# A change to a kernel

A Trainium2 kernel in Tile for eight cores. Each change is traced through the code before it is run; then its result is given, and at the end why.

## The inputs

From the reference program:

~~~python
D_MODEL = 1024
BATCH = 1
SEQ = 256
DEPTH = 2
N_MIXERS = 2
WINDOWS = (128, 512, 2048)
DILATIONS = (1, 4, 16)
N_GROUPS = len(WINDOWS)
N_HEADS = 16
HEAD_DIM = D_MODEL // N_HEADS
ROPE_THETA = 10000.0
POOL_SIZES = (2, 4, 8, 16)
N_POOL_GROUPS = len(POOL_SIZES)
POOL_CH = D_MODEL // N_POOL_GROUPS
D_FF = ((8 * D_MODEL // 3 + 255) // 256) * 256
N_EXPERTS = 8
TOP_K = 2
D_FF_EXPERT = 7 * D_MODEL // 2
MOE_BLOCK = 256
RMS_EPS = 1e-6
MASK_VALUE = -1e30
kernel_name = 'hybrid_dilated_attn_pool_moe_trunk'
_drawn_inputs = setup_float32
def setup_float32(seed: int = 0) -> dict:
    key = jax.random.key(0)
    ks = jax.random.split(key, 16)
    n_even = (DEPTH + 1) // 2
    n_odd = DEPTH // 2
    f32 = jnp.float32
    def nrm(k, shape, fan_in):
        return jax.random.normal(k, shape, f32) * (fan_in ** -0.5)
    def gain(k, shape):
        return 1.0 + 0.1 * jax.random.normal(k, shape, f32)
    return {
        'x': jax.random.normal(ks[0], (BATCH, SEQ, D_MODEL), f32),
        'mix_norm': gain(ks[1], (DEPTH, D_MODEL)),
        'ffn_norm': gain(ks[2], (DEPTH, D_MODEL)),
        'attn_w_qkv': nrm(ks[3], (n_even, D_MODEL, N_GROUPS * 3 * D_MODEL), D_MODEL),
        'attn_w_o': nrm(ks[4], (n_even, D_MODEL, D_MODEL), D_MODEL),
        'pool_w': nrm(ks[5], (n_odd, N_POOL_GROUPS, POOL_CH, POOL_CH), POOL_CH),
        'pool_scale': gain(ks[6], (n_odd, D_MODEL)),
        'dense_w_gate': nrm(ks[7], (n_even, D_MODEL, D_FF), D_MODEL),
        'dense_w_up': nrm(ks[8], (n_even, D_MODEL, D_FF), D_MODEL),
        'dense_w_down': nrm(ks[9], (n_even, D_FF, D_MODEL), D_FF),
        'moe_router': nrm(ks[10], (n_odd, D_MODEL, N_EXPERTS), D_MODEL),
        'moe_w_gate': nrm(ks[11], (n_odd, N_EXPERTS, D_MODEL, D_FF_EXPERT), D_MODEL),
        'moe_w_up': nrm(ks[12], (n_odd, N_EXPERTS, D_MODEL, D_FF_EXPERT), D_MODEL),
        'moe_w_down': nrm(ks[13], (n_odd, N_EXPERTS, D_FF_EXPERT, D_MODEL), D_FF_EXPERT),
        'final_norm': gain(ks[14], (D_MODEL,)),
    }
def setup_float32(seed=0):
    import zlib
    import numpy as np
    out = dict(_drawn_inputs(seed))
    spreads = {}
    factors = {}
    for name, (base, spread) in spreads.items():
        noise = np.random.default_rng([zlib.crc32(name.encode()), seed]).standard_normal(out[name].shape)
        drawn = base * np.exp(spread * noise) if base else spread * noise
        out[name] = __import__('jax').numpy.asarray(drawn.astype(out[name].dtype))
    for name, factor in factors.items():
        out[name] = (out[name] * factor).astype(out[name].dtype)
    return out
def setup_inputs():
    return {k: jnp.asarray(v).astype(jnp.bfloat16) for k, v in setup_float32(0).items()}
~~~

## The kernel

This version passes the check below.

~~~python
import numpy as np
import ml_dtypes
import concourse.bass as bass
from concourse import mybir
from concourse.libnrt import CoreAddress, get_dma_mask_from_physical, logical_to_physical_core_id
BF = mybir.dt.bfloat16
F32 = mybir.dt.float32
ACTF = mybir.ActivationFunctionType
OP = mybir.AluOpType
CORES = ("core_a", "core_b", "hbm")
GROUP = [list(range(8))]
P = 128
SEQ = 256
EPS = 1e-6
CAP = 80
XTRA = 256 - CAP
XH = XTRA // 2
TL = 48
BIG = 1024.0
NEG = -1e30
POOLS = (2, 4, 8, 16)
def input_shard_spec():
    return {
        "attn_w_o": (None, CORES, None),
        "dense_w_gate": (None, None, CORES),
        "dense_w_up": (None, None, CORES),
        "dense_w_down": (None, CORES, None),
        "moe_w_gate": (None, CORES, None, None),
        "moe_w_up": (None, CORES, None, None),
        "moe_w_down": (None, CORES, None, None),
    }
def _tables():
    pool = np.zeros((8, TL, 4, 32), np.float32)
    for r in range(8):
        src = 32 * r - 16 + np.arange(TL)[:, None]
        dst = 32 * r + np.arange(32)[None, :]
        for g, w in enumerate(POOLS):
            cnt = np.minimum(dst + 1, w).astype(np.float32)
            a = ((src >= 0) & (src <= dst) & (dst - src < w)) / cnt
            pool[r, :, g] = a - (src == dst)
    pool = pool.reshape(8, TL, 128).astype(ml_dtypes.bfloat16)
    inv = 10000.0 ** (-np.arange(0, 64, 2, dtype=np.float32) / 64)
    ang = np.arange(SEQ, dtype=np.float32)[None, :] * inv[:, None]
    trig = np.concatenate([np.cos(ang), np.sin(ang)], axis=1).astype(np.float32)
    hi = trig.astype(ml_dtypes.bfloat16)
    lo = (trig - hi.astype(np.float32)).astype(ml_dtypes.bfloat16)
    return pool, np.concatenate([hi, lo], axis=0)
def kernel(tc, ins, outs):
    nc = tc.nc
    out = outs[0]
    tpool, ttrig = _tables()
    cpool = nc.inline_tensor(tpool, name="tabpool")
    ctrig = nc.inline_tensor(ttrig, name="tabtrig")
    def raw(a):
        return a.ins if hasattr(a, "ins") and not isinstance(a.ins, (list, tuple)) else a
    def dep(a, b):
        tc.add_manual_dep(
            raw(a), raw(b).name,
            mybir.DependencyInfo(mybir.DependencyClass.Sync, mybir.DependencyReason.DATA),
            reason="order",
        )
    with (
        tc.sbuf_pool(name="sb", bufs=1) as sb,
        tc.sbuf_pool(name="t4", bufs=3) as t4,
        tc.sbuf_pool(name="t6", bufs=2) as t6,
        tc.sbuf_pool(name="wstream", bufs=26) as wsp,
        tc.sbuf_pool(name="work", bufs=2) as wk,
        tc.psum_pool(name="ps1", bufs=6) as ps1,
        tc.psum_pool(name="psr", bufs=1) as psr,
    ):
        def one(shape, dt=F32):
            return ps1.tile(shape, dt, name="one")
        def warm(n, src):
            jt = one([P, 512])
            for _ in range(n):
                nc.tensor.matmul(jt[:], src[:, 0:P], src, start=True, stop=True)
        def w3(n):
            return wk.tile([P, 768], F32, name="w3", bufs=3)[:, 0:n]
        def b3(n):
            return wk.tile([P, 768], BF, name="b3", bufs=8)[:, 0:n]
        def half(nm):
            return sb.tile([P, SEQ], BF, name=nm)
        stream = []
        def load(dst, src, depth=5):
            d = nc.sync.dma_start(out=dst, in_=src)
            if depth and len(stream) >= depth:
                dep(d, stream[-depth])
            stream.append(d)
            return d
        nc.scalar.preload_act_table_set("natural_log_exp_and_others")
        wz = sb.tile([P, 512], BF, name="wz")
        nc.vector.memset(wz[:], 0.0)
        warm(6, wz[:])
        x_tok = t4.tile([P, 2, 1024], BF, name="t4")
        xsrc = ins["x"][0].rearrange("(b p) d -> p b d", p=P)
        nc.scalar.dma_start(out=x_tok[:, 0, :], in_=xsrc[:, 0, :])
        nc.scalar.dma_start(out=x_tok[:, 1, :], in_=xsrc[:, 1, :])
        vec = sb.tile([40, P], BF, name="vec")
        nc.sync.dma_start(out=vec[0:16, :], in_=ins["mix_norm"][:, :].rearrange("l (k p) -> (l k) p", p=P))
        trig = sb.tile([64, 512], BF, name="trig")
        nc.sync.dma_start(out=trig[:], in_=ctrig[:, :])
        pid = nc.sync.partition_id()
        wqkv = sb.tile([P, 9, 8, P], BF, name="big")
        wsrc = ins["attn_w_qkv"][0].rearrange("(k p) (u c) -> p k u c", p=P, u=9)
        k32 = sb.tile([P, 512], F32, name="k32")
        xl = sb.tile([TL, 1024], BF, name="xl")
        poolA = sb.tile([TL, 128], BF, name="poolA")
        rt8 = sb.tile([8, 1024], BF, name="rt8")
        psrow = sb.tile([1, 1024], BF, name="psrow")
        order = [0, 1, 3, 4, 6, 7, 2, 5, 8]
        for slot, u in enumerate(order):
            load(wqkv[:, slot], wsrc[:, :, u, bass.ds(pid * P, P)], depth=0)
            if slot == 4:
                load(vec[16:32, :], ins["ffn_norm"][:, :].rearrange("l (k p) -> (l k) p", p=P), depth=0)
                load(vec[32:40, :], ins["final_norm"][:].rearrange("(k p) -> k p", p=P), depth=0)
            if slot == 5:
                load(xl[0:16, :], ins["x"][0][bass.ds((pid * 32 + 240) % 256, 16), :], depth=0)
                load(xl[16:48, :], ins["x"][0][bass.ds(pid * 32, 32), :], depth=0)
            if slot == 6:
                load(poolA[:], cpool[bass.ds(pid, 1)].rearrange("o p c -> (o p) c"), depth=0)
                load(rt8[:], ins["moe_router"][0].rearrange("(k p) e -> k (p e)", p=P), depth=0)
            if slot == 7:
                load(psrow[:], ins["pool_scale"][0].unsqueeze(0), depth=0)
        def wchunk():
            return wsp.tile([P, 2048], BF, name="wch")
        wo = wchunk()[:, 0:1024]
        load(wo, ins["attn_w_o"][0])
        wgu = []
        for nm in ("dense_w_gate", "dense_w_up"):
            parts = []
            for kk in range(2):
                a = wchunk()[:, 0:1408].rearrange("p (k c) -> p k c", k=4)
                load(a, ins[nm][0].rearrange("(k p) c -> p k c", p=P)[:, 4 * kk:4 * kk + 4, :])
                parts.append(a)
            wgu.append(parts)
        wd01 = wchunk()[:].rearrange("p (k c) -> p k c", k=2)
        wd2 = wchunk()
        dsr = ins["dense_w_down"][0]
        load(wd01[:, 0], dsr[0:128])
        load(wd01[:, 1], dsr[128:256])
        load(wd2[0:96, 0:1024], dsr[256:352])
        wd = [wd01[:, 0, :], wd01[:, 1, :], wd2[:, 0:1024]]
        pw = wchunk()[:].rearrange("p (k c) -> p k c", k=8)
        psrc = ins["pool_w"][0].rearrange("g (k p) c -> p (g k) c", p=P)
        for q in range(2):
            load(pw[:, 4 * q:4 * q + 4], psrc[:, 4 * q:4 * q + 4])
        gsrc = ins["moe_w_gate"][0, 0].rearrange("(k p) f -> p k f", p=P)
        usrc = ins["moe_w_up"][0, 0].rearrange("(k p) f -> p k f", p=P)
        dsrc = ins["moe_w_down"][0, 0].rearrange("(j p) d -> p j d", p=P)
        NCH = 14
        gch, uch, dch = [], [], []
        for c in range(NCH):
            for lst, s in ((gch, gsrc), (uch, usrc)):
                a = wchunk()[:].rearrange("p (k c) -> p k c", k=8)
                for q0, q1 in ((0, 3), (3, 6), (6, 8)):
                    load(a[:, q0:q1], s[:, q0:q1, c * 256:(c + 1) * 256])
                lst.append(a)
        down_plan = [(c, 4, 0, 512) for c in range(0, 28, 4)]
        for n0 in (512, 768):
            down_plan += [(0, 8, n0, 256), (8, 8, n0, 256), (16, 8, n0, 256), (24, 4, n0, 256)]
        down_map = {}
        def load_down(i):
            c0, nj, n0, w = down_plan[i]
            v = wchunk()[:, 0:nj * w].rearrange("p (j d) -> p j d", j=nj)
            step = 1024 // w
            for q in range(0, nj, step):
                load(v[:, q:q + step], dsrc[:, c0 + q:c0 + q + step, n0:n0 + w])
            for j in range(nj):
                down_map[n0, c0 + j] = v[:, j, :]
        ones16 = sb.tile([P, P], BF, name="ones16")
        nc.gpsimd.memset(ones16[:], 1.0)
        ident_t = sb.tile([P, P], BF, name="ident")
        ident = ident_t[:]
        nc.gpsimd.affine_select(out=ident, in_=ones16[:], pattern=[[-1, P]], compare_op=OP.is_equal, fill=0.0, base=0, channel_multiplier=1)
        epst = sb.tile([P, 1], F32, name="epst")
        nc.gpsimd.memset(epst[:], EPS)
        rep64 = sb.tile([64, 4, 32], BF, name="rep64")
        for i in range(2):
            nc.gpsimd.tensor_copy(rep64[32 * i:32 * i + 32], ident_t[32 * i:32 * i + 32, 32 * i:32 * i + 32].unsqueeze(1).to_broadcast([32, 4, 32]))
        rot_t = sb.tile([P, 2, 2, 32], BF, name="rot")
        idv = ident.rearrange("p (h a c) -> p h a c", h=2, a=2)
        nc.gpsimd.tensor_scalar(out=rot_t[:, :, 0, :], in0=idv[:, :, 1, :], scalar1=-1.0, scalar2=None, op0=OP.mult)
        nc.gpsimd.tensor_copy(rot_t[:, :, 1, :], idv[:, :, 0, :])
        rot = rot_t[:].rearrange("p h a c -> p (h a c)")
        onesf = sb.tile([P, P], F32, name="onesf")
        nc.gpsimd.memset(onesf[:], 1.0)
        fp = t6.tile([P, 2, 8, 4, TL], BF, name="fp", bufs=1)
        nc.gpsimd.memset(fp[:, :, 0, :, 0:16], 0.0)
        iot = sb.tile([P, SEQ], F32, name="iot")
        nc.gpsimd.iota(iot[:], pattern=[[1, SEQ]], base=-int(BIG), channel_multiplier=0, allow_small_or_imprecise_dtypes=True)
        mask = sb.tile([P, 3, 2, P], BF, name="mask")
        nc.gpsimd.memset(mask[:], 0.0)
        nc.gpsimd.affine_select(out=mask[:, 0, 0, :], in_=mask[:, 0, 0, :], pattern=[[1, P]], compare_op=OP.is_ge, fill=NEG, base=0, channel_multiplier=-1)
        nc.gpsimd.affine_select(out=mask[:, :, 1, :], in_=mask[:, :, 1, :], pattern=[[0, 3], [-1, P]], compare_op=OP.is_ge, fill=NEG, base=0, channel_multiplier=1)
        tri_t = sb.tile([P, P], BF, name="tri")
        tri = tri_t[:]
        nc.gpsimd.affine_select(out=tri, in_=ones16[:], pattern=[[1, P]], compare_op=OP.is_gt, fill=0.0, base=0, channel_multiplier=-1)
        gv = sb.tile([P, 40], F32, name="gv")
        def gains(a, b):
            pv = one([P, b - a], BF)
            nc.tensor.transpose(pv[:], vec[a:b, :], ident[a:b, a:b])
            nc.vector.tensor_copy(gv[:, a:b], pv[:])
        gains(0, 16)
        def gb(i, n):
            return gv[:, 8 * i:8 * i + 8].unsqueeze(2).to_broadcast([P, 8, n])
        def rstd_from(ss, rows, cols, name):
            v = sb.tile([P, 2], F32, name=name + "v")
            nc.scalar.activation(v[0:rows, 0:cols], ss, ACTF.Ln, scale=1.0 / 1024, bias=epst[0:rows, :])
            r = sb.tile([P, 2], F32, name=name)
            rstd_from.last = nc.scalar.activation(r[0:rows, 0:cols], v[0:rows, 0:cols], ACTF.Exp, scale=-0.5)
            return r
        ss0 = sb.tile([P, 2], F32, name="ss0")
        ssp = sb.tile([P, 2], F32, name="ssp")
        xg = t4.tile([P, 8, SEQ], BF, name="t4")
        pxs = [one([P, 2, SEQ], BF) for _ in range(4)]
        for b in range(2):
            for k in range(8):
                nc.tensor.transpose(pxs[k // 2][:, k % 2, b * P:(b + 1) * P], x_tok[:, b, k * P:(k + 1) * P], ident)
        sqj = w3(512)
        nc.vector.scalar_tensor_tensor(out=sqj, in0=x_tok[:, 0, 0:512], scalar=1.0, in1=x_tok[:, 0, 0:512], op0=OP.mult, op1=OP.mult, accum_out=ssp[:, 0:1])
        nc.vector.scalar_tensor_tensor(out=sqj, in0=x_tok[:, 0, 512:1024], scalar=1.0, in1=x_tok[:, 0, 512:1024], op0=OP.mult, op1=OP.mult, accum_out=ssp[:, 1:2])
        nc.gpsimd.tensor_tensor(out=ss0[:, 0:1], in0=ssp[:, 0:1], in1=ssp[:, 1:2], op=OP.add)
        jk1 = sb.tile([P, 28 * CAP], BF, name="mh")[:, 0:1024]
        nc.scalar.activation(jk1, x_tok[:, 1, :], ACTF.Square, accum_out=ss0[:, 1:2])
        for q in range(4):
            if q < 3:
                nc.vector.tensor_tensor(out=xg[:, 2 * q:2 * q + 2, :], in0=pxs[q][:], in1=gv[:, 2 * q:2 * q + 2].unsqueeze(2).to_broadcast([P, 2, SEQ]), op=OP.mult)
            else:
                for kk in range(2):
                    k = q * 2 + kk
                    nc.scalar.activation(xg[:, k, :], pxs[q][:, kk, :], ACTF.Copy, scale=gv[:, k:k + 1])
        rstd0 = rstd_from(ss0[:], P, 2, "rstd0")
        dgf = w3(256).rearrange("p (b t) -> p b t", b=2)
        nc.vector.tensor_tensor(out=dgf, in0=ident.unsqueeze(1).to_broadcast([P, 2, P]), in1=rstd0[:].unsqueeze(2).to_broadcast([P, 2, P]), op=OP.mult)
        ptrig = one([P, 512])
        nc.tensor.matmul(ptrig[:], rep64[:].rearrange("p a c -> p (a c)"), trig[:], start=True, stop=True)
        strig = w3(512)
        nc.scalar.copy(strig, ptrig[:])
        rb0 = one([P, SEQ])
        def project(i):
            pq = one([P, SEQ])
            for k in range(8):
                nc.tensor.matmul(pq[:], wqkv[:, i, k, :], xg[:, k, :], start=(k == 0), stop=(k == 7))
            return pq
        def rotate(i, pq):
            ab = b3(512).rearrange("p (s t) -> p s t", s=2)
            nc.vector.tensor_tensor(out=ab, in0=pq[:].unsqueeze(1).to_broadcast([P, 2, SEQ]), in1=k32[:].rearrange("p (s t) -> p s t", s=2), op=OP.mult)
            return ab
        def rotate_sum(i, ab):
            pr = one([P, SEQ])
            nc.tensor.matmul(pr[:], ident, ab[:, 0, :], start=True, stop=False)
            nc.tensor.matmul(pr[:], rot, ab[:, 1, :], start=False, stop=True)
            t = half(f"qk{i}")
            nc.scalar.copy(t[:], pr[:])
            return t
        qk = []
        pq = project(0)
        nc.tensor.matmul(rb0[:], onesf[:], dgf.rearrange("p b t -> p (b t)"), start=True, stop=True)
        nc.vector.tensor_tensor(out=k32[:].rearrange("p (s t) -> p s t", s=2), in0=strig.rearrange("p (s t) -> p s t", s=2), in1=rb0[:].unsqueeze(1).to_broadcast([P, 2, SEQ]), op=OP.mult)
        for i in range(6):
            ab = rotate(i, pq)
            if i < 5:
                pq = project(i + 1)
            qk.append(rotate_sum(i, ab))
        for g, n in ((1, 4), (2, 16)):
            bres = sb.tile([n, P], BF, name=f"bres{g}")
            nc.gpsimd.tensor_copy(bres[:].rearrange("r (a c) -> r a c", c=n), ident_t[0:n, 0:n].unsqueeze(1).to_broadcast([n, P // n, n]))
            pm = one([P, P])
            nc.tensor.matmul(pm[:], bres[:], bres[:], start=True, stop=True)
            rm = sb.tile([P, P], BF, name=f"rm{g}")
            nc.vector.tensor_scalar(out=rm[:], in0=pm[:], scalar1=-1.0, scalar2=-NEG, op0=OP.add, op1=OP.mult)
            nc.gpsimd.tensor_tensor(out=mask[:, g], in0=mask[:, g], in1=rm[:].unsqueeze(1).to_broadcast([P, 2, P]), op=OP.add)
        nc.vector.scalar_tensor_tensor(out=tri, in0=ident, scalar=-BIG, in1=tri, op0=OP.mult, op1=OP.add)
        vt = sb.tile([P, 2, 3, P], BF, name="e1")
        def project_v(g):
            pvv = one([P, 2, P])
            for b in range(2):
                for k in range(8):
                    nc.tensor.matmul(pvv[:, b, :], xg[:, k, b * P:(b + 1) * P], wqkv[:, 6 + g, k, :], start=(k == 0), stop=(k == 7))
            nc.vector.tensor_tensor(out=vt[:, :, g, :], in0=pvv[:], in1=rstd0[:].unsqueeze(2).to_broadcast([P, 2, P]), op=OP.mult)
        lsum = sb.tile([P, 4], F32, name="lsum")
        probs = {}
        def scores(b, h):
            w = P * (b + 1)
            S = w3(3 * w).rearrange("p (g k) -> p g k", g=3)
            mx = None
            for gs in (((0, 1, 2),) if b == 0 else ((0, 1), (2,))):
                pS = one([P, len(gs), w])
                for i, g in enumerate(gs):
                    nc.tensor.matmul(pS[:, i, :], qk[2 * g][64 * h:64 * h + 64, b * P:(b + 1) * P], qk[2 * g + 1][64 * h:64 * h + 64, 0:w], start=True, stop=True)
                m2 = wk.tile([P, 1], F32, name="mx", bufs=4)
                mk = mask[:, gs[0]:gs[-1] + 1, 1, :] if b == 0 else mask[:, gs[0]:gs[-1] + 1].rearrange("p g b k -> p g (b k)")
                nc.vector.tensor_tensor_reduce(
                    out=S[:, gs[0]:gs[-1] + 1, :], in0=pS[:], in1=mk, scale=-0.125,
                    scalar=(3e38 if mx is None else mx[:]), op0=OP.add, op1=OP.min, accum_out=m2[:])
                mx = m2
            pr_ = b3(3 * w)
            nc.scalar.activation(pr_, S.rearrange("p g k -> p (g k)"), ACTF.Exp, scale=-1.0, bias=mx[:], accum_out=lsum[:, 2 * b + h:2 * b + h + 1])
            probs[b, h] = pr_
        PTs = {}
        def flip(b, h):
            nb = 3 * (b + 1)
            pT = one([P, nb, P], BF)
            for i in range(nb):
                nc.tensor.transpose(pT[:, i, :], probs[b, h][:, i * P:(i + 1) * P], ident)
            PT = b3(nb * P).rearrange("p (i q) -> p i q", i=nb)
            (nc.vector.tensor_copy if b == 1 else nc.scalar.copy)(PT, pT[:])
            PTs[b, h] = PT
        o_tok = sb.tile([P, 2, P], BF, name="o_tok")
        rl = sb.tile([P, 4], F32, name="rl")
        pos_ = {}
        def attend(b):
            po = one([P, 2, 64])
            nb = 3 * (b + 1)
            for h in range(2):
                for i in range(nb):
                    g, kb = i // (b + 1), i % (b + 1)
                    nc.tensor.matmul(po[:, h, :], PTs[b, h][:, i, :], vt[:, kb, g, h * 64:(h + 1) * 64], start=(i == 0), stop=(i == nb - 1))
            nc.vector.tensor_tensor(out=o_tok[:, b, :].rearrange("p (h c) -> p h c", h=2), in0=po[:], in1=rl[:, 2 * b:2 * b + 2].unsqueeze(2).to_broadcast([P, 2, 64]), op=OP.mult)
        scores(1, 0)
        scores(1, 1)
        project_v(0)
        flip(1, 0)
        scores(0, 0)
        scores(0, 1)
        project_v(1)
        flip(1, 1)
        flip(0, 0)
        flip(0, 1)
        nc.vector.reciprocal(rl[:], lsum[:])
        project_v(2)
        poT = one([P, SEQ], BF)
        oT = half("qk0")
        for b in (1, 0):
            attend(b)
        for b in (1, 0):
            nc.tensor.transpose(poT[:, b * P:(b + 1) * P], o_tok[:, b, :], ident)
        nc.vector.tensor_copy(oT[:], poT[:])
        fpv = fp[:].rearrange("p q s k t -> p q s (k t)")
        def partial_out(lhs, rhs, nk, dst_ident):
            rc = t6.tile([P, 2, 8, 4 * TL], BF, name="rc", bufs=1)
            with tc.collective(replica_groups=GROUP, shared_outs=[rc[:]], sems=2) as cc:
                incs = []
                for q in range(2):
                    for d in range(2):
                        pd = one([P, 2, SEQ])
                        for dd in range(2):
                            for j in range(nk):
                                nc.tensor.matmul(pd[:, dd, :], lhs(j, 4 * q + 2 * d + dd), rhs(j), start=(j == 0), stop=(j == nk - 1))
                        pv4 = pd[:].rearrange("p k (s t) -> p k s t", s=8)
                        o_main = fp[:, q, :, 2 * d:2 * d + 2, 16:48].rearrange("p s k t -> p k s t")
                        o_halo = fp[:, q, 1:8, 2 * d:2 * d + 2, 0:16].rearrange("p s k t -> p k s t")
                        cp = nc.scalar.copy if d == 0 else nc.vector.tensor_copy
                        cp(o_main, pv4)
                        cp(o_halo, pv4[:, :, 0:7, 16:32])
                    incs.append(cc.remote_dma_broadcast_einops(rc[:, q], fpv[:, q], remote_sem=cc.sems[q], rearrange="R p S f -> S p R f"))
                for q in range(2):
                    cc.wait_inc(cc.sems[q], incs[q], acquire=[rc[:, q]])
            warm(5, fp[:, 1].rearrange("p s k t -> p (s k t)")[:, 0:512])
            for q in range(2):
                for r in range(8):
                    nc.tensor.matmul(resq[q][:].rearrange("p k t -> p (k t)"), dst_ident, rc[:, q, r, :], start=False, stop=(r == 7), skip_group_check=True)
        gains(0, 40)
        resq = [psr.tile([P, 4, TL], F32, name=f"res{q}") for q in range(2)]
        for k in range(8):
            nc.tensor.matmul(resq[k // 4][:, k % 4, :], xl[:, k * P:(k + 1) * P], ident[0:TL, 0:TL], start=(k % 4 == 0), stop=(k % 4 == 3))
        partial_out(lambda j, d: wo[:, d * P:(d + 1) * P], lambda j: oT[:], 1, ident)
        def gh(i, q, n):
            return gv[:, 8 * i + 4 * q:8 * i + 4 * q + 4].unsqueeze(2).to_broadcast([P, 4, n])
        sq1 = wk.tile([P, 8, TL], BF, name="sq", bufs=2)
        xg1 = w3(256).rearrange("p (k t) -> p k t", k=8)
        for q in range(2):
            nc.scalar.activation(sq1[:, 4 * q:4 * q + 4, 0:32], resq[q][:, :, 16:48], ACTF.Square)
            nc.vector.tensor_tensor(out=xg1[:, 4 * q:4 * q + 4, :], in0=resq[q][:, :, 16:48], in1=gh(2, q, 32), op=OP.mult)
        pst = one([P, 32])
        for k in range(8):
            nc.tensor.matmul(pst[:], ones16[:], sq1[:, k, 0:32], start=(k == 0), stop=(k == 7))
        lnv = sb.tile([P, 32], F32, name="lnv")
        nc.scalar.activation(lnv[:], pst[:], ACTF.Ln, scale=1.0 / 1024, bias=epst[:])
        rb1 = sb.tile([P, 32], F32, name="rb1")
        ex1 = nc.scalar.activation(rb1[:], lnv[:], ACTF.Exp, scale=-0.5)
        h1 = half("qk1")
        h1w = fp[:, 1].rearrange("p s k t -> p (s k t)")[:, 0:512]
        nc.vector.tensor_tensor(out=h1[:].rearrange("p (k t) -> p k t", k=8), in0=xg1, in1=rb1[:].unsqueeze(1).to_broadcast([P, 8, 32]), op=OP.mult)
        h1a = t4.tile([P, 8, 8, 32], BF, name="t4")
        h1v = h1a[:].rearrange("p r k t -> p r (k t)")
        with tc.collective(replica_groups=GROUP, shared_outs=[h1v], sems=1) as cc:
            (r_,) = cc.sems
            inc = cc.remote_dma_broadcast_einops(h1v, h1[:], remote_sem=r_, repeat="R p f -> S p R f")
            cc.wait_inc(r_, inc, acquire=[h1v])
        tl = nc.scalar.preload_act_table_set("exp_and_others")
        dep(tl, ex1)
        psb = sb.tile([TL, 1024], F32, name="big")
        for q in range(2):
            pb = one([TL, 512])
            nc.tensor.matmul(pb[:], ones16[0:1, 0:TL], psrow[:, q * 512:(q + 1) * 512], start=True, stop=True)
            nc.vector.tensor_copy(psb[:, q * 512:(q + 1) * 512], pb[:])
        prt = one([P, 8, 8], BF)
        for e in range(8):
            nc.tensor.transpose(prt[:, e, :], rt8[:].rearrange("k (p e) -> k e p", e=8)[:, e, :], ident[0:8, 0:8])
        gR = sb.tile([P, 8, 8], F32, name="gR")
        nc.vector.tensor_tensor(out=gR[:], in0=prt[:].rearrange("p e k -> p k e"), in1=gb(3, 8), op=OP.mult)
        rhl = sb.tile([P, 8, 16], BF, name="rhl")
        nc.vector.tensor_copy(rhl[:, :, 0:8], gR[:])
        nc.vector.tensor_tensor(out=rhl[:, :, 8:16], in0=gR[:], in1=rhl[:, :, 0:8], op=OP.subtract)
        warm(5, h1w)
        identh = sb.tile([P, P], BF, name="identh")
        nc.vector.tensor_scalar(out=identh[:], in0=ident, scalar1=0.5, scalar2=None, op0=OP.mult)
        hid = sb.tile([P, 3, SEQ], BF, name="e1")
        for j in range(3):
            m = 128 if j < 2 else 96
            pf = [one([P, SEQ]), one([P, SEQ])]
            for s, w in enumerate(wgu):
                for k in range(8):
                    nc.tensor.matmul(pf[s][0:m, :].rearrange("p (r t) -> p r t", r=8), w[k // 4][:, k % 4, j * P:j * P + m], h1a[:, :, k, :], start=(k == 0), stop=(k == 7))
            th = w3(256)
            lt = nc.scalar.activation(th[0:m], pf[0][0:m, :], ACTF.Tanh, scale=0.5)
            hh = w3(256)
            nc.vector.scalar_tensor_tensor(out=hh[0:m], in0=th[0:m], scalar=1.0, in1=pf[0][0:m, :], op0=OP.add, op1=OP.mult)
            nc.vector.tensor_tensor(out=hid[0:m, j, :], in0=hh[0:m], in1=pf[1][0:m, :], op=OP.mult)
        partial_out(lambda j, d: wd[j][0:(128 if j < 2 else 96), d * P:(d + 1) * P], lambda j: hid[0:(128 if j < 2 else 96), j, :], 3, identh[:])
        dep(nc.scalar.preload_act_table_set("natural_log_exp_and_others"), lt)
        sq2 = wk.tile([P, 8, TL], BF, name="sq", bufs=2)
        xg2 = b3(384).rearrange("p (k t) -> p k t", k=8)
        for q in range(2):
            nc.scalar.activation(sq2[:, 4 * q:4 * q + 4, :], resq[q][:], ACTF.Square)
            nc.vector.tensor_tensor(out=xg2[:, 4 * q:4 * q + 4, :], in0=resq[q][:], in1=gh(1, q, TL), op=OP.mult)
        pst = one([TL, 1])
        for k in range(8):
            nc.tensor.matmul(pst[:], sq2[:, k, :], ones16[:, 0:1], start=(k == 0), stop=(k == 7))
        rstd2 = rstd_from(pst[:], TL, 1, "rstd2")
        u = wk.tile([TL, 1024], BF, name="u", bufs=1)
        for q in range(2):
            pu = one([TL, 512])
            for g in range(2):
                for kk in range(2):
                    k = 4 * q + 2 * g + kk
                    nc.tensor.matmul(pu[:, g * 256:(g + 1) * 256], xg2[:, k, :], pw[:, k, :], start=(kk == 0), stop=(kk == 1))
            nc.vector.scalar_tensor_tensor(out=u[:, q * 512:(q + 1) * 512], in0=pu[:], scalar=rstd2[0:TL, 0:1], in1=psb[:, q * 512:(q + 1) * 512], op0=OP.mult, op1=OP.mult)
        for k in range(8):
            g = k // 2
            nc.tensor.matmul(resq[k // 4][:, k % 4, 16:48], u[:, k * P:(k + 1) * P], poolA[:, g * 32:(g + 1) * 32], start=False, stop=(k % 4 == 3), skip_group_check=True)
        def half_scale(ptr, rs, out_tile):
            nc.scalar.activation(out_tile[:, 0:512], ptr[0][:], ACTF.Copy, scale=rs[0:32, 0:1])
            nc.vector.tensor_scalar(out=out_tile[:, 512:1024], in0=ptr[1][:], scalar1=rs[0:32, 0:1], scalar2=None, op0=OP.mult)
        def oq(q):
            return resq[q][:, :, 16:48]
        sq3 = wk.tile([P, 8, TL], BF, name="sq", bufs=2)
        xg3 = b3(256).rearrange("p (k t) -> p k t", k=8)
        xh = b3(256).rearrange("p (k t) -> p k t", k=8)
        xlo = b3(256).rearrange("p (k t) -> p k t", k=8)
        hv = [slice(0, 4), slice(4, 8)]
        nc.scalar.activation(sq3[:, hv[0], 0:32], oq(0), ACTF.Square)
        nc.scalar.copy(xh[:, hv[0], :], oq(0))
        nc.vector.tensor_tensor(out=xg3[:, hv[1], :], in0=oq(1), in1=gh(3, 1, 32), op=OP.mult)
        nc.scalar.activation(sq3[:, hv[1], 0:32], oq(1), ACTF.Square)
        nc.scalar.copy(xh[:, hv[1], :], oq(1))
        nc.vector.tensor_tensor(out=xg3[:, hv[0], :], in0=oq(0), in1=gh(3, 0, 32), op=OP.mult)
        nc.vector.tensor_tensor(out=xlo[:, hv[0], :], in0=oq(0), in1=xh[:, hv[0], :], op=OP.subtract)
        nc.vector.tensor_tensor(out=xlo[:, hv[1], :], in0=oq(1), in1=xh[:, hv[1], :], op=OP.subtract)
        ptr = [one([32, 512], BF), one([32, 512], BF)]
        for k in (4, 5, 6, 7, 0, 1, 2, 3):
            nc.tensor.transpose(ptr[k // 4][:, k % 4 * P:(k % 4 + 1) * P], xg3[:, k, :], ident)
        ps3 = one([32, 1])
        for k in range(8):
            nc.tensor.matmul(ps3[:], sq3[:, k, 0:32], ones16[:, 0:1], start=(k == 0), stop=(k == 7))
        rstd3 = rstd_from(ps3[:], 32, 1, "rstd3")
        h4 = sb.tile([32, 1024], BF, name="k32")
        half_scale(ptr, rstd3, h4)
        plg = one([32, 16])
        n = 0
        for src in (xh, xlo):
            for k in range(8):
                nc.tensor.matmul(plg[:], src[:, k, :], rhl[:, k, :], start=(n == 0), stop=(n == 15))
                n += 1
        l1 = sb.tile([32, 8], F32, name="l1")
        nc.vector.tensor_copy(l1[:], plg[:, 8:16])
        lg = sb.tile([32, 8], F32, name="lg")
        nc.vector.tensor_tensor(out=lg[:], in0=plg[:, 0:8], in1=l1[:], op=OP.add)
        top = sb.tile([32, 8], F32, name="top")
        nc.vector.max(out=top[:], in_=lg[:])
        msk = sb.tile([32, 8], BF, name="msk")
        nc.vector.tensor_scalar(out=msk[:], in0=lg[:], scalar1=top[:, 1:2], scalar2=None, op0=OP.is_ge)
        dl = sb.tile([32, 8], F32, name="dl")
        nc.vector.tensor_scalar(out=dl[:], in0=lg[:], scalar1=top[:, 0:1], scalar2=None, op0=OP.subtract)
        el = sb.tile([32, 8], F32, name="el")
        ge = nc.scalar.activation(el[:], dl[:], ACTF.Exp, scale=rstd3[0:32, 0:1])
        dep(nc.scalar.preload_act_table_set("exp_and_others"), ge)
        em = sb.tile([32, 8], F32, name="em")
        es = sb.tile([32, 1], F32, name="es")
        nc.vector.scalar_tensor_tensor(out=em[:], in0=el[:], scalar=1.0, in1=msk[:], op0=OP.mult, op1=OP.mult, accum_out=es[:])
        nc.vector.reciprocal(es[:], es[:])
        gt = sb.tile([32, 8], F32, name="gt")
        nc.vector.tensor_scalar(out=gt[:], in0=em[:], scalar1=es[:], scalar2=0.5, op0=OP.mult, op1=OP.mult)
        h4a = t4.tile([P, 2, 1024], BF, name="t4")
        mka = sb.tile([P, 2, 1], BF, name="mka")
        gta = sb.tile([P, 2, 1], F32, name="gta")
        sz = {"b": 2, "p": 16}
        with tc.collective(replica_groups=GROUP, shared_outs=[h4a[:], mka[:], gta[:]], sems=3) as cc:
            ra, rb_, rc_ = cc.sems
            i0 = cc.remote_dma_broadcast_einops(h4a[:], h4[:], remote_sem=ra, repeat="R (b p) f -> S (R p) b f", sizes=sz)
            i1 = cc.remote_dma_broadcast_einops(mka[:], msk[:].unsqueeze(2), remote_sem=rb_, rearrange="R (b p) S w -> S (R p) b w", sizes=sz)
            i2 = cc.remote_dma_broadcast_einops(gta[:], gt[:].unsqueeze(2), remote_sem=rc_, rearrange="R (b p) S w -> S (R p) b w", sizes=sz)
            cc.wait_inc(rb_, i1, acquire=[mka[:]])
            cc.wait_inc(ra, i0, acquire=[h4a[:]])
            cc.wait_inc(rc_, i2, acquire=[gta[:]])
        big = sb.tile([P, 38 * XTRA + 512], BF, name="big")
        yx = sb.tile([XH, 2, 1024], BF, name="mh")
        ext = sb.tile([P, 8, SEQ], BF, name="ext")
        nc.gpsimd.memset(ext[:], 0.0)
        wt = wk.tile([P, 2 * XTRA], F32, name="u", bufs=1)
        wx = [t4.tile([P, 2048], BF, name="t4") for _ in range(2)]
        ppos = one([P, 2])
        nc.tensor.matmul(ppos[:, 0:2], tri, mka[:, :, 0], start=True, stop=False)
        nc.tensor.matmul(ppos[:, 1:2], ones16[:], mka[:, 0, :], start=False, stop=True)
        pcnt = one([1, 1])
        for b in range(2):
            nc.tensor.matmul(pcnt[:], ones16[:, 0:1], mka[:, b, :], start=(b == 0), stop=(b == 1))
        pos = sb.tile([P, 2], F32, name="pos")
        nc.vector.tensor_copy(pos[:], ppos[:])
        cnt = sb.tile([1, 1], mybir.dt.int32, name="cnt")
        nc.vector.tensor_copy(cnt[:], pcnt[:])
        sel = sb.tile([P, 2, CAP], BF, name="sel")
        for b in range(2):
            nc.vector.tensor_scalar(out=sel[:, b, :], in0=iot[:, 0:CAP], scalar1=pos[:, b:b + 1], scalar2=None, op0=OP.is_equal)
        hs = sb.tile([P, 8, CAP], BF, name="e1")
        for q in range(2):
            pg = one([P, 4, CAP])
            for kk in range(4):
                k = 4 * q + kk
                for b in range(2):
                    nc.tensor.matmul(pg[:, kk, :], h4a[:, b, k * P:(k + 1) * P], sel[:, b, :], start=(b == 0), stop=(b == 1))
            if q == 0:
                nc.vector.tensor_copy(hs[:, 0:4, :], pg[:])
            else:
                nc.scalar.copy(hs[:, 4:8, :], pg[:])
        nsel = nc.values_load(
            cnt[0:1, 0:1], engines=[mybir.EngineType.PE, mybir.EngineType.Activation, mybir.EngineType.DVE],
            min_val=0, max_val=SEQ, skip_runtime_bounds_check_because="a sum of 256 flags that are 0 or 1")
        fsem = {e: tc.alloc_semaphore("over_" + e) for e in "pvad"}
        with tc.If(nsel > CAP):
            bank = [one([P, 512]) for _ in range(6)]
            with tc.tile_critical(sync_engine=mybir.EngineType.Activation):
                selx = big[:, 0:2 * XTRA].rearrange("p (b c) -> p b c", b=2)
                hsx = big[:, 2 * XTRA:10 * XTRA].rearrange("p (k c) -> p k c", k=8)
                mhx = big[:, 10 * XTRA:38 * XTRA]
                combx = big[0:XH, 38 * XTRA:38 * XTRA + 512].rearrange("p (h t) -> p h t", h=2)
                seen = dict.fromkeys("pvad", 0)
                def mark(e, inst, n=1):
                    inst.then_inc(fsem[e], n)
                    seen[e] += n
                def after(eng, e):
                    eng.wait_ge(fsem[e], seen[e])
                for b in range(2):
                    mark("v", nc.vector.tensor_scalar(out=selx[:, b, :], in0=iot[:, CAP:SEQ], scalar1=pos[:, b:b + 1], scalar2=None, op0=OP.is_equal))
                after(nc.tensor, "v")
                for q in range(4):
                    pg = bank[q][:, 0:2 * XTRA].rearrange("p (k c) -> p k c", k=2)
                    for kk in range(2):
                        for b in range(2):
                            m = nc.tensor.matmul(pg[:, kk, :], h4a[:, b, (2 * q + kk) * P:(2 * q + kk + 1) * P], selx[:, b, :], start=(b == 0), stop=(b == 1))
                mark("p", m)
                after(nc.vector, "p")
                for q in range(4):
                    mark("v", nc.vector.tensor_copy(hsx[:, 2 * q:2 * q + 2, :], bank[q][:, 0:2 * XTRA].rearrange("p (k c) -> p k c", k=2)))
                for b in range(2):
                    mark("v", nc.vector.tensor_scalar(out=selx[:, b, :], in0=selx[:, b, :], scalar1=gta[:, b, :], scalar2=None, op0=OP.mult))
                after(nc.tensor, "v")
                pcb = bank[4].bitcast(BF)[0:XH, 0:512].rearrange("p (h t) -> p h t", h=2)
                for h in range(2):
                    for b in range(2):
                        m = nc.tensor.transpose(pcb[:, h, b * P:(b + 1) * P], selx[:, b, h * XH:(h + 1) * XH], ident)
                mark("p", m)
                after(nc.vector, "p")
                for h in range(2):
                    mark("v", nc.vector.tensor_copy(combx[:, h, :].rearrange("p (r b t) -> p b r t", b=2, t=16), pcb[:, h].rearrange("p (b r t) -> p b r t", b=2, t=16)))
                loop_engines = [mybir.EngineType.PE, mybir.EngineType.Activation, mybir.EngineType.DVE]
                b0 = dict(seen)
                with nc.Fori(0, NCH, 1, engines=loop_engines) as i:
                    wvs = [t[:].rearrange("p (s k c) -> p s k c", s=2, k=8) for t in wx]
                    for u in range(2):
                        nc.scalar.wait_ge(fsem["p"], i * 2 + (b0["p"] + u - 1))
                        for s, src in enumerate((gsrc, usrc)):
                            nc.scalar.dma_start(out=wvs[u][:, s], in_=src[:, :, bass.ds(i * 256 + u * P, P)]).then_inc(fsem["d"], 16)
                    for u in range(2):
                        nc.tensor.wait_ge(fsem["d"], i * 64 + (b0["d"] + 32 * u + 32))
                        nc.tensor.wait_ge(fsem["v"], i * 4 + (b0["v"] + 2 * u))
                        for s in range(2):
                            for k in range(8):
                                m = nc.tensor.matmul(bank[s][:, 0:XTRA], wvs[u][:, s, k, :], hsx[:, k, :], start=(k == 0), stop=(k == 7))
                        m.then_inc(fsem["p"], 1)
                        nc.scalar.wait_ge(fsem["p"], i * 2 + (b0["p"] + u + 1))
                        nc.scalar.activation(wt[:, 0:XTRA], bank[0][:, 0:XTRA], ACTF.Tanh, scale=0.5).then_inc(fsem["a"], 1)
                        nc.vector.wait_ge(fsem["a"], i * 2 + (b0["a"] + u + 1))
                        nc.vector.scalar_tensor_tensor(out=wt[:, XTRA:2 * XTRA], in0=wt[:, 0:XTRA], scalar=1.0, in1=bank[0][:, 0:XTRA], op0=OP.add, op1=OP.mult).then_inc(fsem["v"], 1)
                        nc.vector.wait_ge(fsem["v"], i * 4 + (b0["v"] + 2 * u + 1))
                        nc.vector.tensor_tensor(out=mhx[:, bass.ds(i * (2 * XTRA) + u * XTRA, XTRA)], in0=wt[:, XTRA:2 * XTRA], in1=bank[1][:, 0:XTRA], op=OP.mult).then_inc(fsem["v"], 1)
                for e, n in (("p", 2), ("d", 64), ("a", 2), ("v", 4)):
                    seen[e] += n * NCH
                after(nc.tensor, "v")
                zr = ext[:].rearrange("p k t -> p (k t)")
                for n in range(4):
                    nc.tensor.matmul(bank[n][0:XH, :], zr[:, 0:XH], zr[:, 0:512], start=True, stop=False, skip_group_check=True)
                b1 = dict(seen)
                with nc.Fori(0, 7, 1, engines=loop_engines[:2]) as i:
                    for u in range(2):
                        wv = wx[u][:].rearrange("p (j d) -> p j d", j=2)
                        nc.scalar.wait_ge(fsem["p"], i * 2 + (b1["p"] + u - 1))
                        nc.scalar.dma_start(out=wv, in_=dsrc[:, bass.ds(i * 4 + 2 * u, 2), :]).then_inc(fsem["d"], 16)
                        nc.tensor.wait_ge(fsem["d"], i * 32 + (b1["d"] + 16 * u + 16))
                        for j in range(2):
                            for h in range(2):
                                for q in range(2):
                                    m = nc.tensor.matmul(bank[2 * h + q][0:XH, :], mhx[:, bass.ds(i * (4 * XTRA) + ((2 * u + j) * XTRA + h * XH), XH)], wv[:, j, q * 512:(q + 1) * 512], start=False, stop=False, skip_group_check=True)
                        m.then_inc(fsem["p"], 1)
                for e, n in (("p", 14), ("d", 224)):
                    seen[e] += n
                for n in range(4):
                    m = nc.tensor.matmul(bank[n][0:XH, :], zr[:, 0:XH], zr[:, 0:512], start=False, stop=True, skip_group_check=True)
                mark("p", m)
                after(nc.vector, "p")
                for i in range(4):
                    mark("v", nc.vector.tensor_copy(yx[:, i // 2, i % 2 * 512:(i % 2 + 1) * 512], bank[i][0:XH, :]))
                after(nc.tensor, "v")
                for k in range(8):
                    for h in range(2):
                        m = nc.tensor.matmul(bank[k // 2][:, k % 2 * SEQ:(k % 2 + 1) * SEQ], yx[:, h, k * P:(k + 1) * P], combx[:, h, :], start=(h == 0), stop=(h == 1))
                mark("p", m)
                after(nc.vector, "p")
                for k in range(8):
                    mark("v", nc.vector.tensor_copy(ext[:, k, :], bank[k // 2][:, k % 2 * SEQ:(k % 2 + 1) * SEQ]))
        selg = sb.tile([P, 2, CAP], BF, name="selg")
        for b in range(2):
            nc.vector.tensor_scalar(out=selg[:, b, :], in0=sel[:, b, :], scalar1=gta[:, b, :], scalar2=None, op0=OP.mult)
        mh = sb.tile([P, 28, CAP], BF, name="mh")
        comb = sb.tile([CAP, SEQ], BF, name="comb")
        for c in range(NCH):
            pe = one([P, 2, 2, CAP])
            for f in range(2):
                for s, w in enumerate((gch[c], uch[c])):
                    for k in range(8):
                        nc.tensor.matmul(pe[:, s, f, :], w[:, k, f * P:(f + 1) * P], hs[:, k, :], start=(k == 0), stop=(k == 7))
            load_down(c)
            if c == NCH - 1:
                load_down(NCH)
            th = w3(2 * CAP).rearrange("p (f c) -> p f c", f=2)
            lt = nc.scalar.activation(th, pe[:, 0], ACTF.Tanh, scale=0.5)
            hh = w3(2 * CAP).rearrange("p (f c) -> p f c", f=2)
            nc.vector.scalar_tensor_tensor(out=hh, in0=th, scalar=1.0, in1=pe[:, 0], op0=OP.add, op1=OP.mult)
            nc.vector.tensor_tensor(out=mh[:, 2 * c:2 * c + 2, :], in0=hh, in1=pe[:, 1], op=OP.mult)
            if c == 2:
                pcb = one([P, SEQ], BF)
                for b in range(2):
                    nc.tensor.transpose(pcb[0:CAP, b * P:(b + 1) * P], selg[:, b, :], ident)
                nc.scalar.copy(comb[:].rearrange("p (r b t) -> p b r t", b=2, t=16), pcb[0:CAP, :].rearrange("p (b r t) -> p b r t", b=2, t=16))
        dep(nc.scalar.preload_act_table_set("natural_log_exp_and_others"), lt)
        y = sb.tile([CAP, 1024], BF, name="y")
        part = t4.tile([P, 2048], BF, name="t4")
        mrecv = t4.tile([P, 2048], BF, name="t4")
        sq4 = wk.tile([P, 8, TL], BF, name="sq", bufs=2)
        xg4 = b3(256).rearrange("p (k t) -> p k t", k=8)
        ptr = [one([32, 512], BF), one([32, 512], BF)]
        ps4 = one([32, 1])
        pieces = [(0, 4, 0), (4, 2, 512), (6, 2, 768)]
        def piece_view(t, pi):
            k0, nk, _ = pieces[pi]
            return t[:, k0 * 256:(k0 + nk) * 256].rearrange("p (s f) -> p s f", s=8)
        def down(pi):
            k0, nk, n0 = pieces[pi]
            w = nk * P
            py = one([P, 512])
            for j in range(28):
                nc.tensor.matmul(py[0:CAP, 0:w], mh[:, j, :], down_map[n0, j], start=(j == 0), stop=(j == 27))
            nc.vector.tensor_copy(y[:, n0:n0 + w], py[0:CAP, 0:w])
        def combine(pi):
            k0, nk, n0 = pieces[pi]
            pview = part[:, k0 * 256:(k0 + nk) * 256].rearrange("p (s k t) -> p s k t", s=8, k=nk)
            for d in range(nk):
                pd = one([P, SEQ])
                nc.tensor.matmul(pd[:], ident, ext[:, k0 + d, :], start=True, stop=False)
                nc.tensor.matmul(pd[:], y[:, (k0 + d) * P:(k0 + d + 1) * P], comb[:], start=False, stop=True)
                cp = nc.scalar.copy if d % 2 == 0 else nc.vector.tensor_copy
                cp(pview[:, :, d, :], pd[:].rearrange("p (s t) -> p s t", s=8))
        def finish_sum(pi):
            k0, nk, _ = pieces[pi]
            mv = mrecv[:, k0 * 256:(k0 + nk) * 256].rearrange("p (r k t) -> p r k t", r=8, k=nk)
            tgt = resq[k0 // 4][:, k0 % 4:k0 % 4 + nk, 16:48]
            for r in range(8):
                nc.tensor.matmul(tgt, ident, mv[:, r], start=False, stop=(r == 7), skip_group_check=True)
            nc.scalar.activation(sq4[:, k0:k0 + nk, 0:32], tgt, ACTF.Square)
            nc.vector.tensor_tensor(out=xg4[:, k0:k0 + nk, :], in0=tgt, in1=gv[:, 32 + k0:32 + k0 + nk].unsqueeze(2).to_broadcast([P, nk, 32]), op=OP.mult)
        def finish_flip(pi):
            k0, nk, _ = pieces[pi]
            for k in range(k0, k0 + nk):
                nc.tensor.matmul(ps4[:], sq4[:, k, 0:32], ones16[:, 0:1], start=(k == 0), stop=(k == 7))
            for k in range(k0, k0 + nk):
                nc.tensor.transpose(ptr[k // 4][:, k % 4 * P:(k % 4 + 1) * P], xg4[:, k, :], ident)
        with tc.collective(replica_groups=GROUP, shared_outs=[mrecv[:]], sems=3) as cc:
            def send(pi):
                return cc.remote_dma_broadcast_einops(piece_view(mrecv, pi), piece_view(part, pi), remote_sem=cc.sems[pi], rearrange="R p S f -> S p R f")
            def arrive(pi, inc):
                k0, nk, _ = pieces[pi]
                cc.wait_inc(cc.sems[pi], inc, acquire=[mrecv[:, k0 * 256:(k0 + nk) * 256]])
            down(0)
            combine(0)
            i0 = send(0)
            down(1)
            combine(1)
            i1 = send(1)
            arrive(0, i0)
            finish_sum(0)
            finish_flip(0)
            down(2)
            combine(2)
            i2 = send(2)
            arrive(1, i1)
            finish_sum(1)
            finish_flip(1)
            arrive(2, i2)
        finish_sum(2)
        finish_flip(2)
        rstd4 = rstd_from(ps4[:], 32, 1, "rstd4")
        yo = sb.tile([32, 1024], BF, name="yo")
        half_scale(ptr, rstd4, yo)
        xf = t4.tile([P, 2, 1024], BF, name="t4")
        nc.gpsimd.memset(xf[:], 0.0)
        with tc.collective(replica_groups=GROUP, shared_outs=[xf[:]], sems=1) as cc:
            for arm in tc.SwitchCoreId([mybir.EngineType.Pool], n=128):
                rank = arm.logical % 8
                root = CoreAddress.from_physical(logical_to_physical_core_id(arm.logical - rank, arm.node_id_4))
                legal = get_dma_mask_from_physical(int(arm) % 128, logical_to_physical_core_id(arm.logical - rank, arm.node_id_4))
                mask8, n8 = 0, 0
                for bit in range(16):
                    if legal >> bit & 1 and n8 < 8:
                        mask8 |= 1 << bit
                        n8 += 1
                assert n8 == 8
                cc.remote_dma(xf[32 * (rank % 4):32 * (rank % 4) + 32, rank // 4, :], yo[:], remote_sem=cc.sems[0], pid=root.pnc, routing_id=root.rid, dma_engine_mask=mask8)
                if rank == 0:
                    cc.wait_inc(cc.sems[0], 64, acquire=[xf[:]])
        for b in range(2):
            (nc.sync if b == 0 else nc.scalar).dma_start(out=out[0][b * P:(b + 1) * P, :], in_=xf[:, b, :])
~~~

## The check

Each version is built for the chip and then run in the instruction-level simulator with its race detector on. The run must end, and the outputs must be finite and agree with the reference within bounds. A version can fail by a data race, a semaphore race, a deadlock, NaN or inf, wrong values, a read of memory that it has not written, or a refusal by the build. The simulator fills memory that was never written with NaN and refuses most reads of bytes that still belong to an earlier tile. Tile gives a tile its slot at its first write; tiles of one tag take their slots in the order in which the code first writes them, while other ready work may be reordered; a deadlock over slots is found when the kernel is built.

## Change 1, to the kernel above

~~~diff
--- before.py
+++ after.py
@@ -12,7 +12,7 @@
 P = 128
 SEQ = 256
 EPS = 1e-6
-CAP = 80
+CAP = 60
 XTRA = 256 - CAP
 XH = XTRA // 2
 TL = 48
~~~

### Trace

1. The one hunk sets `CAP` from 80 to 60. Derived: `XTRA = 196` (was 176), `XH = 98` (was 88). Touched, among others: `sel`, `selg`, `hs`, `mh`, `comb`, `y`, `pe`, `py`, `pcb`; `big`, `yx`, `wt`, the `bank` views; and the predicate `tc.If(nsel > CAP)`.

2. Space. The `big` tile is 38*196+512 = 7960 BF16 = 15920 bytes, against 9*8*128*2 = 18432 for `wqkv` under that name. The `mh` name holds `yx` at 4096 bytes, `mh` at 28*60*2 = 3360 and `jk1`, whose 1680 elements cover the slice `[:, 0:1024]`; the maximum falls from 4480 to 4096. `wt` is 392*4 = 1568, below `u` at 2048. `hs` is 960, below `vt` at 1536. Nothing grows past its slot maximum.

3. PSUM shapes. `pe` is 4*60*4 = 960 bytes and `pg` the same. In the branch, `bank[q][:, 0:2 * XTRA]` is 392 of 512 fp32. `bank[4].bitcast(BF)[0:XH, 0:512]` uses 512 of 1024 BF16. All stay inside one bank.

4. Do selected ranks still split without gap? `iot` holds -1024 + column, and `pos` is rank - 1024 for a chosen token. `iot[:, 0:CAP]` covers ranks 0..59 and `iot[:, CAP:SEQ]` covers 60..255, which is 196 columns, equal to `XTRA`. 196 is even, so two halves of 98 cover it.

5. Main path at 60 rows. `py[0:CAP, 0:w]` writes partitions 0..59, starting a fresh group with `start=(j == 0)`. `y` is [60,1024], `comb` [60,256], and `comb` and the columns of `y` that each `combine` reads are written before it. The contraction there reads exactly 60 partitions. Does a K=60 product following the K=128 `ident` product in one bank collide as different row tiles? Both start at partition 0, and the 128-row one occupies the rows the smaller one needs, so they are not disjoint row tiles. The transpose of `selg[:, b, :]` writes 128 unit-step BF16 columns, an even run. Closed.

6. Which way does the branch go? 256 tokens with two choices over 8 experts give a mean of 64. With 60 some cores must enter: eight counts summing to 512 cannot all be at most 60. Whether 80 was ever exceeded is not printed. The branch must therefore be traced as live code.

7. Branch setup counts. Marks: v=2 (`selx`), p=1, v=6 (`hsx`), v=8 (scaled `selx`), p=2, v=10 (`combx`). The in-place scaling of `selx` follows the DVE wait on p=1, so PE has finished the gather. `b0` is p=2, v=10, a=0, d=0.

8. First loop. Trip 0, u=0: ACT waits p>=1, met; u=1: p>=2, met. PE waits d>=32 and v>=10, then raises p to 3; ACT waits p>=3, raises a to 1; DVE waits a>=1, raises v to 11, waits 11, raises to 12. For u=1 PE waits d>=64, v>=12. Trip 7, u=0: ACT waits p>=15, exactly the count after trip 6, u=0, the last reader of `wx[0]`. Trip 13 writes `mhx` at 13*392+196 = 5292, ending at 5488 = 28*196. PE's v wait covers DVE's reads of `bank[0]`, `bank[1]` and `wt` before they are overwritten. Closed.

9. Can increments of u=1 meet the d>=32 wait? In trip 0 four transfers of 16 on one semaphore may be outstanding. The Trainium skill's DMA page warns that two in-flight DMAs sharing a semaphore can fill each other's count. The printed waits do not rule it out on silicon. Whether the detector counts one queue's transfers as unordered is not shown. This remains the open risk; its text does not depend on `CAP`, but its execution does.

10. Second loop. Start p=30, d=896, v=66. The last slice starts at 6*784+3*196+98 = 5390 and ends at 5488. Outputs land in `bank[2 * h + q][0:XH, :]`, opened by the zero product with `start=True` on the same 98 partitions, so the later `start=False` products accumulate properly. `ext` is zero from its memset when read through `zr`.

11. Tail. `yx` and `combx` have 98 written partitions, and the product contracts 98. Two groups share a bank, but the first finishes before the second begins, so clearing bits loses nothing. `ext` then adds in `combine`; main and extra ranks are disjoint. The gate 0.5 sits in `gt` for both paths.

12. Every dimension follows the constant and the overflow arithmetic agrees for 98-wide halves. The riskiest access is PE's read of `wx[0]`, guarded by `nc.tensor.wait_ge(fsem["d"], i * 64 + (b0["d"] + 32 * u + 32))`. A pass is forecast, with a semaphore race as the chief alternative.

Verdict before the run: it passes the check (chance of passing: 66 in 100).

### Result

The version failed with a semaphore race.

~~~text
concourse.bass_interp.WorkerRaceCondition: Worker process crashed during simulation: 2 (exit code 1), 6 (exit code 1), 7 (exit code 1), 8 (exit code 1)
Worker 2 raised bass_rust.SemaphoreRace: PE (I-5030) waits for semaphore $112 over_d >= 32, which can be met by Activation (I-1119) (incremented it to 16), Activation (I-1120) (incremented it to 32) and also by Activation (I-1120) (incremented it to 32), Activation (I-1124) (incremented it to 48): on hardware the wait may pass after either.
(The other workers' errors are in this exception's `raised`, and on stderr.)
~~~

## Trying a fix

Step 9 names this fault: I-1119 and I-1120 load `wx[0]`, I-1124 belongs to `wx[1]`, and PE's `over_d` wait for 32 can pass on a mixture. The second loop repeats the slip with 16 per transfer. Each buffer needs its own semaphore, which keeps both prefetches.

~~~diff
--- before.py
+++ after.py
@@ -538,5 +538,5 @@
             cnt[0:1, 0:1], engines=[mybir.EngineType.PE, mybir.EngineType.Activation, mybir.EngineType.DVE],
             min_val=0, max_val=SEQ, skip_runtime_bounds_check_because="a sum of 256 flags that are 0 or 1")
-        fsem = {e: tc.alloc_semaphore("over_" + e) for e in "pvad"}
+        fsem = {e: tc.alloc_semaphore("over_" + e) for e in "pvade"}
         with tc.If(nsel > CAP):
             bank = [one([P, 512]) for _ in range(6)]
@@ -546,5 +546,5 @@
                 mhx = big[:, 10 * XTRA:38 * XTRA]
                 combx = big[0:XH, 38 * XTRA:38 * XTRA + 512].rearrange("p (h t) -> p h t", h=2)
-                seen = dict.fromkeys("pvad", 0)
+                seen = dict.fromkeys("pvade", 0)
                 def mark(e, inst, n=1):
                     inst.then_inc(fsem[e], n)
@@ -582,7 +582,7 @@
                         nc.scalar.wait_ge(fsem["p"], i * 2 + (b0["p"] + u - 1))
                         for s, src in enumerate((gsrc, usrc)):
-                            nc.scalar.dma_start(out=wvs[u][:, s], in_=src[:, :, bass.ds(i * 256 + u * P, P)]).then_inc(fsem["d"], 16)
+                            nc.scalar.dma_start(out=wvs[u][:, s], in_=src[:, :, bass.ds(i * 256 + u * P, P)]).then_inc(fsem["de"[u]], 16)
                     for u in range(2):
-                        nc.tensor.wait_ge(fsem["d"], i * 64 + (b0["d"] + 32 * u + 32))
+                        nc.tensor.wait_ge(fsem["de"[u]], i * 32 + (b0["de"[u]] + 32))
                         nc.tensor.wait_ge(fsem["v"], i * 4 + (b0["v"] + 2 * u))
                         for s in range(2):
@@ -596,5 +596,5 @@
                         nc.vector.wait_ge(fsem["v"], i * 4 + (b0["v"] + 2 * u + 1))
                         nc.vector.tensor_tensor(out=mhx[:, bass.ds(i * (2 * XTRA) + u * XTRA, XTRA)], in0=wt[:, XTRA:2 * XTRA], in1=bank[1][:, 0:XTRA], op=OP.mult).then_inc(fsem["v"], 1)
-                for e, n in (("p", 2), ("d", 64), ("a", 2), ("v", 4)):
+                for e, n in (("p", 2), ("d", 32), ("e", 32), ("a", 2), ("v", 4)):
                     seen[e] += n * NCH
                 after(nc.tensor, "v")
@@ -607,6 +607,6 @@
                         wv = wx[u][:].rearrange("p (j d) -> p j d", j=2)
                         nc.scalar.wait_ge(fsem["p"], i * 2 + (b1["p"] + u - 1))
-                        nc.scalar.dma_start(out=wv, in_=dsrc[:, bass.ds(i * 4 + 2 * u, 2), :]).then_inc(fsem["d"], 16)
-                        nc.tensor.wait_ge(fsem["d"], i * 32 + (b1["d"] + 16 * u + 16))
+                        nc.scalar.dma_start(out=wv, in_=dsrc[:, bass.ds(i * 4 + 2 * u, 2), :]).then_inc(fsem["de"[u]], 16)
+                        nc.tensor.wait_ge(fsem["de"[u]], i * 16 + (b1["de"[u]] + 16))
                         for j in range(2):
                             for h in range(2):
@@ -614,5 +614,5 @@
                                     m = nc.tensor.matmul(bank[2 * h + q][0:XH, :], mhx[:, bass.ds(i * (4 * XTRA) + ((2 * u + j) * XTRA + h * XH), XH)], wv[:, j, q * 512:(q + 1) * 512], start=False, stop=False, skip_group_check=True)
                         m.then_inc(fsem["p"], 1)
-                for e, n in (("p", 14), ("d", 224)):
+                for e, n in (("p", 14), ("d", 112), ("e", 112)):
                     seen[e] += n
                 for n in range(4):
~~~

Each wait now counts only its own buffer's transfers. The next increment on that semaphore follows the `over_p` count raised after the wait, also from loop one into loop two. Counts per semaphore are 448 after the first loop and 560 after the second. One more semaphore is needed. A fault later in the branch could have been hidden, but its remaining waits count increments of in-order engines, so a pass is likely. Chance of passing: 85 in 100.

The patched version passed the check.

The pass confirms the patched version in this check, though it was not run on a chip. The patch cures the fault: each PE wait has a count that only its own slot's loads raise. It costs one semaphore and gives up no overlap and no part of the change; `CAP` stays 60. The down loop was split in the same run, so no run shows that its hunks were needed. No other printed DMA wait in the branch shares a count between slots.

## Why change 1 failed

The deciding rule: an increment outside a wait's count that can stand in for a counted one is safe only if it is ordered after the wait or after the increments counted. The other slot's loads were neither. The Trainium skill's DMA page asks for one semaphore per in-flight slot. Before the change, likely no core entered the branch.

On a chip the harm is real: that page reports stale partitions on trn2 from this pattern. Not run on a chip.

The trace in hindsight. Step 8's "Closed" holds for the p, a and v counts only; it took the wait d>=32 as met by its own slot's loads. Step 9 met the fault and left it open: "Whether the detector counts one queue's transfers as unordered is not shown." The check lists a semaphore race among its failures, and the DMA page cited there says completion is not FIFO per issuing engine, so one queue gives no order of these loads' increments to rely on. The guards p >= 1 and p >= 2 in trip 0, both met at the start, showed all four loads in flight, so the step should have closed as a fault on every core that enters the branch.

Step 12 then named `nc.tensor.wait_ge(fsem["d"], i * 64 + (b0["d"] + 32 * u + 32))` as the guard of the riskiest read, although step 9 had shown it open.

Step 10 checked sums in the down loop but never asked whether `b1["d"] + 16 * u + 16` can be met by the other slot's load. For u=0 it can in every trip, because the u=1 load waits only for the p count of the trip before. The patched version splits that count as well.

Step 6 was right that some core must enter (512 choices exceed 480).

To carry over. When a change can make a hand-synchronised branch execute, check every wait in it for increments that it does not count and that can stand in for counted ones: each must be ordered after the wait or after the increments counted. If transfers for two slots can be in flight on one semaphore, a threshold below their combined total does not show that the first slot landed.
